# A change to a kernel

A Trainium2 kernel in raw Bass. Each change is traced through the code before it is run; then its result is given, and at the end why.

## The inputs

From the reference program:

~~~python
D_MODEL = 1024
BATCH = 1
SEQ = 256
DEPTH = 2
MEM_TOKENS = 256
GRID_W = 64
A_HEADS = 4
A_HEAD_DIM = D_MODEL // 8
A_WIDTH = A_HEADS * A_HEAD_DIM
A_CONV = 5
A_CHUNK = 128
B_HEADS = 8
B_HEAD_DIM = D_MODEL // 16
B_WIDTH = B_HEADS * B_HEAD_DIM
NA_ROWS = 8
NA_COLS = 16
C_HEADS = 8
C_HEAD_DIM = D_MODEL // 16
C_WIDTH = C_HEADS * 2 * C_HEAD_DIM
Q_BLOCK = 128
X_HEADS = 4
X_HEAD_DIM = D_MODEL // X_HEADS
FFN_HIDDEN = -(-8 * D_MODEL // (3 * 256)) * 256
ROPE_THETA = 10000.0
LN_EPS = 1e-5
DEEPNORM_ALPHA = (2 * DEPTH) ** 0.25
DEEPNORM_BETA = (8 * DEPTH) ** -0.25
N_EVEN = (DEPTH + 1) // 2
N_ODD = DEPTH // 2
EVEN_IN = 4 * A_WIDTH + 4 * A_HEADS + 3 * B_WIDTH
STATE_NEG = -1e30
CTX_LEN = 256
HEAD_DIM = 64
GROUP_W = D_MODEL // 4
N_HEADS = GROUP_W // HEAD_DIM
N_KV_HEADS = N_HEADS // 2
GQ = N_HEADS // N_KV_HEADS
KV_W = N_KV_HEADS * HEAD_DIM
IN_W = 5 * GROUP_W + 2 * (GROUP_W + 2 * KV_W)
SHORT_CONV = 3
CONF_CONV = 31
WINDOW = 128
N_EXPERTS = 16
EPS = 1e-6
def setup_inputs(seed=0):
    out = dict(first_inputs(seed))
    for name, value in second_inputs(seed + 1).items():
        if name != "x":
            out[name + "_2"] = value
    return out
def setup_inputs(seed=0):
    import zlib
    import numpy as np
    out = dict(_drawn_inputs(seed))
    spreads = {}
    factors = {'even_rpb': 8.0,
     'odd_lambda': 7.376,
     'odd_subln_g': 7.491,
     'ada_b_2': 3.68,
     'norm1_g_2': 8.0,
     'norm2_g_2': 45.183,
     'conv_b_b_2': 64.0,
     'conv_ln_g_2': 200.0,
     'conv_ln_b_2': 200.0,
     'sink_2': 8.0,
     'q_norm_g_2': 189.024,
     'k_norm_g_2': 64.0,
     'final_g_2': 200.0,
     'conv_b_w_2': 3.478}
    for name, (base, spread) in spreads.items():
        noise = np.random.default_rng([zlib.crc32(name.encode()), seed]).standard_normal(out[name].shape)
        drawn = base * np.exp(spread * noise) if base else spread * noise
        out[name] = __import__('jax').numpy.asarray(drawn.astype(out[name].dtype))
    for name, factor in factors.items():
        out[name] = (out[name] * factor).astype(out[name].dtype)
    return out
~~~

## The kernel

This version passes the check below. Parts that the changes do not touch are left out, as marked.

~~~python
import math
from contextlib import ExitStack
import numpy as np
import concourse.bass as bass
from concourse import mybir
F32 = mybir.dt.float32
F32R = mybir.dt.float32r
ALU = mybir.AluOpType
ACT = mybir.ActivationFunctionType
AX = mybir.AxisListType
P = 128
D = 1024
KC = D // P
SEQ = 256
T2 = SEQ // P
DEPTH = 2
A_HEADS, A_CONV = 4, 5
B_HEADS = 8
GRID_W, NA_ROWS, NA_COLS = 64, 8, 16
# ... lines 20 to 22 left out
FFN = 2816
FC = FFN // P
ALPHA = (2 * DEPTH) ** 0.25
# ... lines 26 to 36 left out
UK, UN = 4, 512
RING = 12
# ... lines 39 to 48 left out
for _name, _n in (("ident", 128), ("rot32", 128), ("rot16", 128), ("blk64", 128), ("ones", 128), ("cos1", 256),
                  ("sin1", 256), ("cos2", 256), ("sin2", 256), ("mlmask", 1024), ("winmask", 512),
                  ("namask", 64), ("iota", 32), ("sel4", 512)):
    CONSTS[_name] = (_at, _n)
# ... lines 53 to 59 stand in the diff
          "aff", "top", "out_dma", "ab_in", "logit_max", "router_in", "u_in2", "uvar", "ssq2", "short", "ssq_act", "cleared")
def weight_plan(w):
    units = []
    def block(key, mat, n0, n1, kc=KC):
# ... lines 64 to 66 left out
    def matrix(key, mat, kc=KC):
# ... lines 68 to 79 left out
    for layer in range(DEPTH):
# ... lines 81 to 95 left out
    for layer in range(DEPTH):
# ... lines 97 to 109 left out
    def mark(self, kind, key, n=1):
        self.count[kind] = self.count.get(kind, 0) + n
        assert (kind, key) not in self.seen, (kind, key)
# ... lines 113 to 115 left out
def build(nc, w, out, table, stop=None):
# ... lines 117 to 121 left out
    unit_at, n = {}, 0
    for key, _ in units:
        unit_at[key] = n
        n += 1 if key[0] != "experts" else len(moe_units(key[1])) * (NE // experts_per_group(key[1]))
    with ExitStack() as ctx:
# ... lines 127 to 134 left out
        ring, ring_r = both("ring", [P, RING, UK, UN])
# ... lines 136 to 141 left out
        xT, xT_r = both("xT", [P, KC, 2 * SEQ])
        arena, arena_r = both("arena", [P, 15488])
        stats = sb("stats", [P, 4, 2, 6])
        mv = sb("mv", [P, 4, 2])
        std = sb("std", [P, 4])
        rstd = sb("rstd", [P, 4])
# ... lines 148 to 151 left out
        bank = [ctx.enter_context(nc.psum_tensor(f"bank{i}", [P, 512], F32)) for i in range(8)]
        def aff_of(seqs):
            return aff[:, :, 0:seqs, 0:NE].rearrange("p t s e -> p s t e")
        def con(name):
            at, n = CONSTS[name]
            return const[:, at:at + n]
        def col(name, i=0, n=1):
            return cols[:, COLS[name][0] + i:COLS[name][0] + i + n]
        def area(at, *shape, of=arena):
            n = int(np.prod(shape))
            v = of[:, at:at + n]
            if len(shape) == 1:
                return v
            names = "abcd"[:len(shape)]
            return v.rearrange(f"p ({' '.join(names)}) -> p {' '.join(names)}", **dict(zip(names, shape)))
        ident = con("ident")
        decay = [area(1024, 2, 2, 256), area(3072, 2, 2, 256)]
        nab = area(4096, T2, B_HEADS, 256)
        ln_row = area(4096, 2, D)
# ... lines 171 to 183 left out
        qT = area(8192, 8, SEQ)
        kT = area(10240, 8, SEQ)
# ... lines 186 to 192 stand in the diff
        g2, g3 = (x[0:4, t, :].rearrange("p (s k) -> p s k", k=SEQ) for t in (2, 3))
        g_in, g_forget, g_c, g_tmp = g2[:, 0:2], g2[:, 2:4], g3[:, 0:2], g3[:, 2:4]
# ... lines 195 to 235 left out
        S = {k: sem(k) for k in EVENTS}
# ... lines 237 to 239 left out
        bank_full = [sem(f"bank_full{i}") for i in range(8)]
# ... lines 241 to 244 left out
        dve_step = sem("dve_step")
        act_step = sem("act_step")
        pool_step = sem("pool_step")
        def signal(kind, key, n=1):
            marks.mark(kind, key, n)
            return S[kind], n
        def after(kind, key):
            return S[kind], marks.value(kind, key)
        def slot_of(u):
            if u < first2:
                return RAW_AT + u % RAW_SLOTS, raw_in[u % RAW_SLOTS], 16 * (u // RAW_SLOTS + 1)
            v = u - first2
            return v % RING, ring_in[v % RING], 16 * (v // RING + 1)
        def wide_of(slot):
            return ring[:, slot].rearrange("p a b -> p (a b)").rearrange("p (c n) -> p c n", c=2)
        def hi_of(u):
            return ring_r[:, HI_AT + place[u] % HI_SLOTS]
        def hid_T(c):
            return (hT_hi[0][:, c] if c < 16 else hT_hi[1][:, c - 16]), hT_lo[:, c]
        fills, filled, halves_read = {}, [0] * 8, [0]
        last_fill, last_reader, last_out = [None], {}, {}
        def full(key):
            b, n = fills[key]
            return bank_full[b], n
        def freed(key):
            return bank_free[fills[key][0]], 1
        def bank_of(key):
            return bank[fills[key][0]]
# ... lines 273 to 317 left out
        def _(pe):
            def open_bank(key, b):
                fills[key] = (b, filled[b] + 1)
                if filled[b]:
                    pe.wait_ge(bank_free[b], filled[b])
                filled[b] += 1
                return bank[b]
            dense = [0]
# ... lines 326 to 331 stand in the diff
                return ring[:, slot]
            def w_block(key, kc=KC):
                halves = [weights(key + (h,)) for h in range(-(-kc // UK))]
                return lambda c: halves[c // UK][:, c % UK]
            def filled_now(key):
                b, n = fills[key]
                last_fill[0] = (bank_full[b], n)
                return bank_full[b], 1
            def read(key, n):
                for h in range(n):
# ... lines 342 to 349 stand in the diff
                pe.matmul(dst, w_lo, v_hi, start=False, stop=False)
                return pe.matmul(dst, w_hi, v_lo, start=False, stop=last)
            def half_through(key, h, mm):
# ... lines 353 to 367 stand in the diff
                            mm.then_inc(*filled_now(key + ("out", j)))
# ... lines 369 to 388 stand in the diff
                    b = dense_bank(key + ("out", t))
                    for c in range(KC):
                        mm = pe.matmul(b[:, :], src(c, t), wb(c), start=(c == 0), stop=(c == KC - 1))
                    mm.then_inc(*filled_now(key + ("out", t)))
                read(key, 2)
            def to_T(key, rows, tiles):
                for t in tiles:
                    for h in range(2):
                        b = dense_bank(key + (t, h))
                        for c in range(4):
                            mm = pe.transpose(b[:, P * c:P * c + P], rows(t)[:, (4 * h + c) * P:(4 * h + c + 1) * P], ident)
                        mm.then_inc(*filled_now(key + (t, h)))
            def x_parts(c):
                return x_hi[:, c], x_lo[:, c]
            def m_parts(c):
                return m_hi[:, c], m_lo[:, c]
            def y_parts(c):
                return x_hi[:, c], y1_lo[:, c]
            def scores(u):
                parts = 1 if u["keys"] == 256 else 2
                for part in range(parts):
# ... lines 410 to 417 left out
                    mm.then_inc(bank_full[fills[("s",) + u["key"] + (part,)][0]], 1)
# ... lines 419 to 476 left out
            mm.then_inc(bank_full[7], 1)
            def mlstm_scores(h):
# ... lines 479 to 482 left out
                mm.then_inc(bank_full[6], 1)
                if h == 0:
                    pe.wait_ge(*after("silu", 7))
# ... lines 486 to 488 left out
                mm.then_inc(bank_full[4 + h % 2], 1)
# ... lines 490 to 502 left out
                turn(u)
                values(u)
# ... lines 505 to 517 stand in the diff
                    b = bank_of(key)
                else:
                    b = open_bank(key, 5 + g) if g else dense_bank(key)
                ws = [weights(key + (h, j)) for j in range(4)]
                for k in range(UK):
# ... lines 523 to 527 left out
                else:
                    mm.then_inc(*filled_now(key))
                for j in range(4):
                    last_reader[unit_at[key + (h, j)]] = last_fill[0] if h else (half_read, halves_read[0])
            def ada_T(l, g):
# ... lines 533 to 536 left out
                mm.then_inc(*filled_now(("modsT", l, g)))
            out_proj(("even_out",))
            for layer in range(DEPTH):
                if layer == 1:
                    pe.wait_ge(*after("xT", (2, T2 - 1, 1)))
                    for b in range(4):
                        project_T(("odd_in", b), x_parts)
                        for j in range(2):
                            for m in range(2):
                                c = 4 * b + 2 * j + m
                                pe.wait_ge(*after("proj", ("raw", c)))
                                r = open_bank(("rot", c), 4 + c % 2)
                                pe.matmul(r[:, 0:SEQ], con("rot32"), raw[:, c % 2, :], start=True, stop=True)\
                                  .then_inc(bank_full[4 + c % 2], 1)
                    for b in (4, 5):
                        project_rows(("odd_in", b), x_parts)
                    pe.wait_ge(*after("rope_out", 15))
                    pe.wait_ge(*after("proj", ("odd_in", 5, "out", 1)))
                    def diff_scores(u):
                        for m in range(2):
                            h = u["n"]
                            b = open_bank(("s",) + u["key"] + (m,), (4, 2)[h % 2] + m)
                            for t in range(2):
                                mm = pe.matmul(b[:, 256 * t:256 * t + 256], half(qT, h, m)[:, t * P:t * P + P],
                                               half(kT, h, m), start=True, stop=True)
                            mm.then_inc(*filled_now(("s",) + u["key"] + (m,)))
                    def square_sums(u):
                        pe.wait_ge(*after("ssq", u["n"]))
                        b = open_bank(("ss", u["n"]), u["n"] % 2)
                        pe.matmul(b[:, 0:SEQ], con("ones"), raw[:, u["n"] % 2, :], start=True, stop=True)\
                          .then_inc(*filled_now(("ss", u["n"])))
# ... lines 568 to 578 left out
                    pe.wait_ge(*after("y_lo", ("diff", C_HEADS - 1)))
                    out_proj(("odd_out",))
                n0 = 3 * layer
# ... lines 582 to 590 stand in the diff
                    project_T(("mem_q", layer, b), x_parts)
                if layer == 0:
                    pe.wait_ge(*after("sc_silu", 0))
                ada_rows(layer, 0, 0)
                pe.wait_ge(*after("proj", ("mem_q", layer, 1, "out", 1)))
# ... lines 596 to 600 left out
                pe.wait_ge(*after("xT", (n0 + 1, T2 - 1, 1)))
                for b in range(-(-FFN // UN)):
                    width = min(UN, FFN - b * UN)
                    project_T(("gate", layer, b), x_parts, width)
                    project_T(("up", layer, b), x_parts, width)
                    if b < 4:
# ... lines 607 to 615 stand in the diff
                return
            for layer in range(DEPTH):
                seqs = 2 if layer == 0 else 1
                n_tok = SEQ * seqs
                tiles = range(2 * seqs)
                def gate_rows_of(kind):
                    for s in range(seqs):
                        pe.wait_ge(*after("diag", (layer, kind, s)))
                        for h in range(2):
                            b = dense_bank(("gbc", layer, kind, s, h))
                            pe.matmul(b[:, :], con("ones"), diag[:, 4 * h:4 * h + 4, :].rearrange("p a b -> p (a b)"),
                                      start=True, stop=True).then_inc(*filled_now(("gbc", layer, kind, s, h)))
                def hidden_T(kind, ts, use=None):
                    for t in ts:
                        pe.wait_ge(*after("xhat", (layer, kind, t)))
                    for c in range(KC):
# ... lines 632 to 634 left out
                        mm.then_inc(*filled_now(("h", layer, kind, c)))
                        if use and c >= 3:
                            use(c - 3)
                    if use:
                        for c in range(KC - 3, KC):
                            mm = use(c)
                        mm.then_inc(*filled_now(("logits", layer)))
                hidden_T(0, range(4))
                pe.wait_ge(*after("hT", (layer, 0, KC - 2)))
                pe.wait_ge(*after("hT_odd", (layer, 0, KC - 1)))
# ... lines 645 to 751 left out
                def product(i, bi, dst, src):
# ... lines 753 to 807 left out
        def _(sp):
# ... lines 809 to 822 left out
            for key, view in units:
# ... lines 824 to 858 left out
                elif before is not None:
                    sp.wait_ge(*last_reader[before])
                sp.dma_start(ring[:, slot, 0:view.shape[1], 0:view.shape[2]], view).then_inc(loaded, 16)
                u += 1
            for t in range(T2):
                sp.wait_ge(*after("x_ready", (5 if stop else "final", t)))
# ... lines 865 to 867 left out
        def _(pool):
# ... lines 869 to 873 left out
            def norm_rows_in(i):
                if i == 0:
                    pool.wait_ge(*after("oT", ("na", B_HEADS - 1)))
                else:
                    for t in range(T2):
                        pool.wait_ge(*after("x_ready", (i - 1, t)))
                for k, name in enumerate(("ln_g", "ln_b")):
                    pool.dma_start(ln_row[:, k, :], w[name][i // 3, i % 3].partition_broadcast(P))\
                        .then_inc(*signal("ln_row_in", (i, k), 16))
            def place_of(*key):
                return place[unit_at[key]] + HI_SLOTS - 1
            at = {place_of("even_out", 0, 0): 0, place_of("mem_q", 0, 0, 0): 1, place_of("gate", 0, 0, 0): 2,
                  place_of("odd_in", 0, 0): 3, place_of("mem_q", 1, 0, 0): 4, place_of("gate", 1, 0, 0): 5}
            for i, u in enumerate(split_units):
# ... lines 888 to 894 stand in the diff
                                       w["rpb_windows"][:, :, ROWS - 1 - r:2 * ROWS - 1 - r, :]).then_inc(*signal("nab_in", r, 16))
                if i in at:
# ... lines 897 to 902 left out
            for t in range(T2):
                pool.wait_ge(*after("x_ready", (4, t)))
            pool.dma_start(x[:, 2:4, :], w["ctx_2"][0].rearrange("(t p) d -> p t d", p=P)).then_inc(*signal("ctx_in", 0, 16))
            steps = [0]
            def link(ins):
                steps[0] += 1
                ins.then_inc(pool_step, 1)
                pool.wait_ge(pool_step, steps[0])
# ... lines 911 to 917 left out
            for layer in range(DEPTH):
# ... lines 919 to 921 left out
                if layer == 1:
                    pool.wait_ge(*after("x2", (0, 1, 3)))
# ... lines 924 to 944 left out
        def _(act):
            steps = [0]
            def link(ins):
                steps[0] += 1
                ins.then_inc(act_step, 1)
                act.wait_ge(act_step, steps[0])
            split, hold = [0], [len(split_units)]
            def split_through(n):
                while split[0] < min(n + 1, hold[0]):
                    i = split[0]
                    u = split_units[i]
                    kc, n_col = units[u][1].shape[1:]
# ... lines 957 to 962 left out
            def follow(block_key, last=True):
                h = 0
                while block_key + (h,) in unit_at:
                    more = block_key + (h + 1,) in unit_at
                    if more or last:
                        split_through(place[unit_at[block_key + (h,)]] + HI_SLOTS)
                    h += 1
            def evac(key, dst, func=ACT.Copy):
# ... lines 971 to 975 left out
                src = bank_of(key)[:, 0:int(np.prod(dst.shape[1:]))]
                if len(dst.shape) == 3:
                    src = src.rearrange("p (a b) -> p a b", a=dst.shape[1])
# ... lines 979 to 982 left out
            def done(kind, key):
                act.sem_inc(*signal(kind, key))
            def to_T(key, event, dst, t):
                for h in range(2):
                    act.wait_ge(*full(key + (h,)))
                    act.activation(dst[:, 4 * h:4 * h + 4, t * P:t * P + P], bank_of(key + (h,))[:, :].rearrange("p (a b) -> p a b", a=4),
                                   ACT.Copy).then_inc(*signal("xT_hi", event + (h,)))
# ... lines 990 to 1004 left out
            def exps(u, scale_in=True):
                parts = 1 if u["keys"] == 256 else 2
# ... lines 1007 to 1010 left out
                for t in range(2):
                    if u["bias"] is None:
                        key = ("s",) + u["key"] + (0 if parts == 1 else t,)
                        act.wait_ge(*full(key))
                        src = bank_of(key)[:, 0:512] if parts == 2 else bank_of(key)[:, 256 * t:256 * t + 256]
                        scale = u["scale"]
                    else:
                        src, scale = pr[:, t, :], 1.0
# ... lines 1019 to 1070 left out
            for c in range(8):
                act.wait_ge(*after("conv", c))
                act.activation(qkT[:, c, :], qkT[:, c, :], ACT.Silu).then_inc(*signal("silu", c))
# ... lines 1074 to 1097 left out
            for layer in range(DEPTH):
                if layer == 1:
                    act.wait_ge(*after("lam_sums", 0))
                    link(act.activation(lam[:, 2:4], lam[:, 0:2], ACT.Exp))
                    done("lam_exps", 0)
                    for b in range(4):
                        for j in range(2):
                            for m in range(2):
                                c = 4 * b + 2 * j + m
                                if m == 0:
                                    follow(("odd_in", b), last=False)
                                    act.wait_ge(*full(("odd_in", b, "out", j)))
                                if c >= 2:
                                    act.wait_ge(*after("rope_out", c - 2))
                                else:
# ... lines 1113 to 1119 stand in the diff
                            evac(("odd_in", b, "out", t), v_rows[:, t, 512 * (b - 4):512 * (b - 4) + 512])
                            done("proj", ("odd_in", b, "out", t))
                    def diff_exps(u):
                        act.wait_ge(*after("nmax", u["key"]))
                        for m in range(2):
# ... lines 1125 to 1129 left out
                            act.sem_inc(*freed(key))
                        done("probs_exp", u["key"])
                    def diff_out(u):
# ... lines 1133 to 1138 left out
                        act.sem_inc(*freed(key))
# ... lines 1140 to 1148 left out
                    act.activation(dvar, dvar, ACT.Sqrt).then_inc(*signal("rstd", "diff"))
# ... lines 1150 to 1181 left out
                for k in range(FC // 2):
# ... lines 1183 to 1189 left out
                    act.sem_inc(*freed(key))
                    done("silu", (layer, k))
                    if key == last_out[key[:-2]]:
                        follow(("gate", layer, b))
                        follow(("up", layer, b))
                        for i in range(2 * b, k + 1):
# ... lines 1196 to 1202 stand in the diff
                                act.wait_ge(*full(("modsT", layer, 0)))
                            elif layer:
                                act.wait_ge(*full(("modsT", 0, 1)))
# ... lines 1206 to 1211 left out
            def squares_of(layer, kind, ts):
                mine = scalar_tiles(layer, kind, ts)
                if (layer, kind) == (0, 0):
                    act.wait_ge(*after("ctx_in", 0))
                    act.wait_ge(*after("var", (5, T2 - 1)))
                for t in mine:
                    if (layer, kind, t) == (0, 0, 0):
                        act.wait_ge(*after("x_ready", (5, 0)))
                    if kind == 1:
                        act.wait_ge(*after("x2", (layer, 0, t)))
                    elif layer:
                        act.wait_ge(*after("x2", (0 if layer == 1 else DEPTH - 1, 1, t)))
                    ins = act.activation(xhat[:, t, :], x[:, t, :], ACT.Square, accum_out=mv[:, t, 0:1])
                ins.then_inc(*signal("ssq_act", (layer, kind)))
            for layer in range(DEPTH):
# ... lines 1227 to 1301 left out
                act.activation(std[:, 0:len(tiles)], mv[:, 0:len(tiles), 1], ACT.Sqrt).then_inc(*signal("rstd", ("u", layer)))
# ... lines 1303 to 1317 left out
                with act.Fori(0, NE // G) as i:
                    for nb in range(2):
                        act.wait_ge(m["quarters"], 12 * i + 4)
                        act.activation(moe_silu[:, nb, :], bank[nb][:, :], ACT.Silu).then_inc(m["silu"], 1)
                    act.wait_ge(m["g_full"], i + 1)
                    n = P * len(tiles)
                    act.activation(moe_g[:, 0:n], bank[4][:, 0:n], ACT.Copy).then_inc(m["g_sb"], 1)
                    for nb in range(2):
                        act.wait_ge(m["ht_full"], 2 * i + nb + 1)
                        act.activation(moe_hT[:, 4 * nb:4 * nb + 4, :].rearrange("p a b -> p (a b)"), bank[4 + nb][:, :], ACT.Copy)\
                           .then_inc(m["ht_sb"], 1)
                    for nb in range(2):
                        act.wait_ge(m["quarters"], 12 * i + 12)
                        act.activation(moe_y[:, 512 * nb:512 * nb + 512], bank[4 + nb][:, :], ACT.Copy).then_inc(m["y_sb"], 1)
            squares_of("final", 0, range(T2))
            act.wait_ge(*after("ssq2", ("final", 0)))
            act.activation(std[:, 0:2], mv[:, 0:2, 1], ACT.Sqrt).then_inc(*signal("rstd", "final"))
        @block.vector
        def _(dve):
            steps = [0]
            def link(ins):
                steps[0] += 1
                ins.then_inc(dve_step, 1)
                dve.wait_ge(dve_step, steps[0])
            def done(kind, key):
                dve.sem_inc(*signal(kind, key))
            def drop(key):
                dve.sem_inc(*freed(key))
            def ada_T(l, g):
                key = ("modsT", l, g)
                dve.wait_ge(*full(key))
                src = bank_of(key)[:, :].rearrange("p (q j r) -> p j q r", q=4, j=4)[:, :, :, 0:2]
                at = COLS["ada_b"][0] + 48 * l + 16 * g
                bias = cols[:, at:at + 16].rearrange("p (j q) -> p j q", j=4).unsqueeze(3).to_broadcast([P, 4, 4, 2])
# ... lines 1352 to 1376 stand in the diff
                    src = bank_of(key + (h,))[:, :].rearrange("p (a b) -> p a b", a=4)
                    at = (slice(None), slice(4 * h, 4 * h + 4), slice(t * P, t * P + P))
                    link(dve.tensor_tensor(lo[at], src, hi[at], ALU.subtract))
                    drop(key + (h,))
# ... lines 1381 to 1384 left out
            def maxima(u):
                parts = 1 if u["keys"] == 256 else 2
# ... lines 1387 to 1389 left out
                for part in range(parts):
# ... lines 1391 to 1393 left out
                    src = bank_of(key)[:, :].rearrange("p (t k) -> p t k", k=u["keys"])
                    if u["bias"] is not None:
# ... lines 1396 to 1400 left out
                        src = pr[:, ts, :]
# ... lines 1402 to 1419 left out
            def output(u, gate=None):
                key = ("o",) + u["key"]
                dve.wait_ge(*full(key))
                for i, (y, p0) in enumerate(u["y"]):
                    src = bank_of(key)[p0:p0 + y.shape[0], 256 * i:256 * i + 256]
                    if gate is not None:
                        link(dve.tensor_tensor(y, src, gate, ALU.mult))
                        src = y
                    if u["parts"] is not None:
                        hi, lo = u["parts"][i]
# ... lines 1430 to 1446 left out
            def gates():
                dve.wait_ge(*after("gate_b_in", 0))
                dve.wait_ge(*after("xT", ("mem", T2 - 1, 1)))
                for kind, dst in ((0, g_in), (1, g_forget)):
                    dve.wait_ge(*full(("gates", kind)))
                    src = bank_of(("gates", kind))[0:4, :].rearrange("p (d k) -> p d k", d=2)
# ... lines 1453 to 1456 left out
                dve.scalar_tensor_tensor(g_tmp, g_forget, -1.0, g_forget, ALU.mult, ALU.max).then_inc(*signal("gate_abs", 0))
                dve.wait_ge(*after("gate_exp", 0))
                dve.tensor_scalar(g_tmp, g_tmp, 1.0, None, ALU.add).then_inc(*signal("gate_ln1", 0))
# ... lines 1460 to 1486 left out
                link(dve.tensor_scalar(qkT[:, c, :], qk_pad[:, c, 0:SEQ], col("conv", c), None, ALU.mult))
                for j in range(1, A_CONV):
                    ins = dve.scalar_tensor_tensor(qkT[:, c, :], qk_pad[:, c, j:j + SEQ], col("conv", 8 * j + c), qkT[:, c, :],
                                                   ALU.mult, ALU.add)
# ... lines 1491 to 1534 left out
            dve.wait_ge(*after("proj", "a_o"))
# ... lines 1536 to 1551 left out
            for layer in range(DEPTH):
                n0 = 3 * layer
                if layer == 1:
# ... lines 1555 to 1559 left out
                    link(ins)
                    done("lam_sums", 0)
                    dve.wait_ge(*after("lam_exps", 0))
                    link(dve.tensor_tensor(lam[:, 4:5], lam[:, 3:4], lam[:, 2:3], ALU.subtract))
                    link(dve.tensor_scalar(lam[:, 5:6], lam[:, 4:5], -LAM_INIT, None, ALU.add))
                    link(dve.tensor_scalar(lam[:, 6:7], col("subln"), 1.0 - LAM_INIT, None, ALU.mult))
# ... lines 1566 to 1576 stand in the diff
                            key = ("s",) + u["key"] + (k,)
                            dve.wait_ge(*full(key))
                            link(dve.tensor_reduce(small[:, m, 12 + 2 * k:14 + 2 * k],
                                                   bank_of(key)[:, :].rearrange("p (t k) -> p t k", t=2), AX.X, ALU.max))
# ... lines 1581 to 1607 left out
                    dve.wait_ge(*after("rstd", "diff"))
# ... lines 1609 to 1612 left out
                    for h in range(C_HEADS):
                        dve.wait_ge(*after("y_hi", ("diff", h)))
                        dve.tensor_tensor(y1_lo[:, h], y1T[:, h, :], x_hi[:, h], ALU.subtract).then_inc(*signal("y_lo", ("diff", h)))
# ... lines 1616 to 1618 left out
                residual_norm(n0 + 1, ("mem_o", layer))
                norm_T(n0 + 1)
                for k in range(FC // 2):
# ... lines 1622 to 1636 stand in the diff
                residual_norm(n0 + 2, ("down", layer))
                if layer == 0:
                    norm_T(n0 + 2)
# ... lines 1640 to 1652 left out
            def norm_rows(layer, kind, ts):
# ... lines 1654 to 1661 left out
                dve.wait_ge(*after("rstd", ("n2", layer, kind) if layer != "final" else "final"))
# ... lines 1663 to 1671 left out
            for layer in range(DEPTH):
# ... lines 1673 to 1750 left out
                for nb in range(2):
                    for t in tiles:
# ... lines 1753 to 1756 left out
                        xs = x[:, t, 512 * nb:512 * nb + 512]
# ... lines 1758 to 1813 left out
                def rows_in(i):
                    for h in range(2):
                        dve.wait_ge(m["xg_full"], 2 * i + h + 1)
                        for s in range(seqs):
                            shape = [P, 4, G, CAP]
                            src = bank[6 + h][:, :].rearrange("p (c e s k) -> p c e s k", c=4, e=G, s=seqs)[:, :, :, s, :]
                            tmp, dst = (v[:, 4 * h:4 * h + 4, :].rearrange("p c (e s k) -> p c e s k", e=G, s=seqs)[:, :, :, s, :] for v in (moe_tmp, moe_x))
# ... lines 1821 to 1855 left out
                    dve.tensor_tensor(x[:, t, :], x[:, t, :], a, ALU.add).then_inc(*signal("x2", (layer, 1, t)))
                dve.wait_ge(*after("x2", (layer, 1, tiles[-1])))
# ... lines 1858 to 1863 left out
def consts():
# ... lines 1865 to 1870 left out
    for name, r in (("rot32", 32), ("rot16", 16)):
        m = np.zeros((P, P), np.float32)
        lo = p[(p // r) % 2 == 0]
# ... lines 1874 to 1894 left out
    kc = np.arange(GRID_W)[None]
# ... lines 1896 to 1902 left out
def layout(a):
# ... lines 1904 to 1907 left out
    parts = {
# ... lines 1909 to 1937 left out
~~~

## The check

Each version is built for the chip and then run in the instruction-level simulator with its race detector on. The run must end, and the outputs must be finite and agree with the reference within bounds. A version can fail by a data race, a semaphore race, a deadlock, NaN or inf, wrong values, a read of memory that it has not written, or a refusal by the build. The simulator fills memory that was never written with NaN and refuses most reads of bytes that still belong to an earlier tile. The race detector takes semaphore waits and drains, with what follows from them, as order. Queue order serves between TensorE's matmuls and transposes, except in the row-tile case below; on another engine it does not order a compute instruction's write after an earlier compute instruction's read, whatever the distance. It also counts as data races, when nothing orders them, two engines on one PSUM bank and 32-partition quadrant, reads included; two matmuls from different row tiles of one tiling mode into one bank and quadrant; and two Pool instructions in which different Q7 cores both read or both write the same 16 partitions, the cores being counted from each operand's start partition. A wait on an engine's compute instruction covers its earlier compute instructions. Most reads of SBUF or PSUM bytes last written under another tensor's name are refused, padding included.

## Change 1, to the kernel above

~~~diff
--- before.py
+++ after.py
@@ -53,7 +53,7 @@
     _at += _n
 NCONST = _at
 EVENTS = ("const_in", "ident_in", "cols_in", "gate_b_in", "gate_w_in", "sink_in", "x_in", "mem_in", "ctx_in", "nab_in", "ln_row_in", "final_row_in", "xT", "proj",
-          "var", "rstd", "x_ready", "x2", "conv", "silu", "gate_abs", "gate_exp", "gate_ln1", "gate_ln",
+          "var", "rstd", "x_ready", "x_half", "x2", "conv", "silu", "gate_abs", "gate_exp", "gate_ln1", "gate_ln",
           "gate_rows", "gate_cols", "decay", "decay_exp", "nmax", "probs", "probs_exp",
           "probsT", "oT", "rope_out", "sq", "rms", "hid", "lam_in", "lam_sums", "lam_exps", "zero", "ssq", "sc_silu",
           "mods_rows", "mods", "diag", "gates_bc", "u_in", "uconv", "u_norm", "yb", "xhat", "hT", "hT_odd", "aff_exp", "w_hi", "w_lo", "xT_hi", "y_hi", "y_lo", "h_full", "h_hi", "gate_w_hi",
@@ -186,7 +186,6 @@
         v_rows = area(12288, T2, D)
         raw = area(14336, 2, SEQ)
         rcos = area(14848, 2, SEQ)
-        hT = area(8192, FC, SEQ)
         hT_lo = area(8192, FC, SEQ, of=arena_r)
         hT_hi = [area(0, 16, SEQ, of=arena_r), area(6144, FC - 16, SEQ, of=arena_r)]
         hsilu = area(13824, 2, 512)
@@ -326,6 +325,10 @@
             def dense_bank(key):
                 dense[0] += 1
                 return open_bank(key, dense[0] % 4)
+            side = [0]
+            def side_bank(key):
+                side[0] += 1
+                return open_bank(key, 4 + side[0] % 4)
             def weights(key):
                 slot, loaded, n = slot_of(unit_at[key])
                 pe.wait_ge(loaded, n)
@@ -342,8 +345,9 @@
                     last_reader[unit_at[key + (h,)]] = last_fill[0]
             def split_weights(key, h):
                 u = unit_at[key + (h,)]
-                pe.wait_ge(*after("w_lo", u))
-                return hi_of(u), ring_r[:, slot_of(u)[0]]
+                return u, hi_of(u), ring_r[:, slot_of(u)[0]]
+            def chunk_split(u, c):
+                pe.wait_ge(*after("w_lo", (u, c)))
             def passes(dst, w_parts, x_parts, first, last):
                 (w_hi, w_lo), (v_hi, v_lo) = w_parts, x_parts
                 pe.matmul(dst, w_hi, v_hi, start=first, stop=False)
@@ -353,15 +357,17 @@
                 halves_read[0] += 1
                 last_reader[unit_at[key + (h,)]] = (half_read, halves_read[0])
                 mm.then_inc(half_read, 1)
-            def project_T(key, src, width=512):
-                out_banks = [dense_bank(key + ("out", j)) for j in range(width // 256)]
+            def project_T(key, src, width=512, new_bank=dense_bank):
+                out_banks = [new_bank(key + ("out", j)) for j in range(width // 256)]
                 last_out[key] = key + ("out", len(out_banks) - 1)
                 for h in range(2):
-                    hi, lo = split_weights(key, h)
+                    u, hi, lo = split_weights(key, h)
                     for j, b in enumerate(out_banks):
                         for m in range(2):
                             c0 = (2 * j + m) * P
                             for c in range(UK):
+                                if j == m == 0:
+                                    chunk_split(u, c)
                                 mm = passes(b[:, SEQ * m:SEQ * m + SEQ], (hi[:, c, c0:c0 + P], lo[:, c, c0:c0 + P]), src(UK * h + c),
                                             h == m == c == 0, h == m == 1 and c == UK - 1)
                         if h == 1:
@@ -369,20 +375,34 @@
                     if h == 0:
                         half_through(key, 0, mm)
                 last_reader[unit_at[key + (1,)]] = last_fill[0]
-            def project_rows(key, src, kc=KC):
-                out_banks = [dense_bank(key + ("out", t)) for t in range(T2)]
+            def project_rows(key, src, kc=KC, new_bank=dense_bank, ready=None):
+                out_banks = [new_bank(key + ("out", t)) for t in range(T2)]
                 last_out[key] = key + ("out", T2 - 1)
-                for h in range(-(-kc // UK)):
-                    hi, lo = split_weights(key, h)
-                    for t, b in enumerate(out_banks):
-                        for c in range(UK * h, min(UK * h + UK, kc)):
-                            mm = passes(b[:, :], tuple(v[:, t * P:t * P + P] for v in src(c)), (hi[:, c - UK * h], lo[:, c - UK * h]),
-                                        c == 0, c == kc - 1)
-                        if c == kc - 1:
-                            mm.then_inc(*filled_now(key + ("out", t)))
-                    if c < kc - 1:
-                        half_through(key, h, mm)
-                last_reader[unit_at[key + (h,)]] = last_fill[0]
+                n_units = -(-kc // UK)
+                parts = {}
+                def unit_through(h, t):
+                    if t == 0:
+                        parts[h] = split_weights(key, h)
+                    u, hi, lo = parts[h]
+                    for c in range(UK * h, min(UK * h + UK, kc)):
+                        if t == 0:
+                            if ready:
+                                ready(c)
+                            chunk_split(u, c - UK * h)
+                        mm = passes(out_banks[t][:, :], tuple(v[:, t * P:t * P + P] for v in src(c)), (hi[:, c - UK * h], lo[:, c - UK * h]),
+                                    c == 0, c == kc - 1)
+                    return mm
+                for h in range(n_units - 2):
+                    for t in range(T2):
+                        mm = unit_through(h, t)
+                    half_through(key, h, mm)
+                for t in range(T2):
+                    for h in (n_units - 2, n_units - 1):
+                        mm = unit_through(h, t)
+                        if h == n_units - 2 and t == T2 - 1:
+                            half_through(key, h, mm)
+                    mm.then_inc(*filled_now(key + ("out", t)))
+                last_reader[unit_at[key + (n_units - 1,)]] = last_fill[0]
             def project_rows2(key, src, tiles):
                 wb = w_block(key)
                 for t in tiles:
@@ -505,13 +525,17 @@
             pe.wait_ge(*after("proj", ("even_in", 6, "out", 1)))
             attend(na_units)
             pe.wait_ge(*after("oT", ("na", B_HEADS - 1)))
-            def out_proj(key, kc=KC, src=y_parts):
+            def out_proj(key, kc=KC, src=y_parts, ready=None):
                 for nb in range(2):
-                    project_rows(key + (nb,), src, kc)
+                    project_rows(key + (nb,), src, kc, ready=ready if nb == 0 else None)
             def norm_T(i):
                 for t in range(T2):
-                    pe.wait_ge(*after("x_ready", (i, t)))
-                    to_T(("xT", i), lambda t: x[:, t, :], [t])
+                    for h in range(2):
+                        pe.wait_ge(*after("x_ready" if h else "x_half", (i, t)))
+                        b = side_bank(("xT", i, t, h))
+                        for c in range(4):
+                            mm = pe.transpose(b[:, P * c:P * c + P], x[:, t, (4 * h + c) * P:(4 * h + c + 1) * P], ident)
+                        mm.then_inc(*filled_now(("xT", i, t, h)))
             def ada_rows(l, g, h):
                 key = ("ada", l, g)
                 if h == 1:
@@ -582,9 +606,9 @@
                 if layer == 0:
                     pe.wait_ge(*after("xT", ("mem", T2 - 1, 1)))
                 for b in range(2):
-                    project_T(("mem_kv", layer, b), m_parts)
+                    project_T(("mem_kv", layer, b), m_parts, new_bank=side_bank)
                 for b in range(2, 4):
-                    project_rows(("mem_kv", layer, b), m_parts)
+                    project_rows(("mem_kv", layer, b), m_parts, new_bank=side_bank)
                 norm_T(n0)
                 pe.wait_ge(*after("xT", (n0, T2 - 1, 1)))
                 for b in range(2):
@@ -607,9 +631,11 @@
                         ada_rows(layer, 1 + b // 2, b % 2)
                     if b in (0, 2):
                         ada_T(layer, b // 2)
-                pe.wait_ge(*after("hid", (layer, FC // 2 - 1)))
                 ada_T(layer, 2)
-                out_proj(("down", layer), FC, hid_T)
+                def hidden_ready(c):
+                    if c % 2 == 0:
+                        pe.wait_ge(*after("hid", (layer, c // 2)))
+                out_proj(("down", layer), FC, hid_T, hidden_ready)
                 if layer == 0:
                     norm_T(n0 + 2)
             if stop:
@@ -888,7 +914,8 @@
                 kc, n = units[u][1].shape[1:]
                 whole, lo = (r[:, slot_of(u)[0], 0:kc, 0:n] for r in (ring, ring_r))
                 pool.wait_ge(*after("w_hi", u))
-                pool.tensor_tensor(lo, whole, hi_of(u)[:, 0:kc, 0:n], ALU.subtract).then_inc(*signal("w_lo", u))
+                for c in range(kc):
+                    pool.tensor_tensor(lo[:, c], whole[:, c], hi_of(u)[:, c, 0:n], ALU.subtract).then_inc(*signal("w_lo", (u, c)))
                 if i == HI_SLOTS:
                     for r in range(ROWS):
                         pool.dma_start(nab[64 * (r % 2):64 * (r % 2) + 64, r // 2, :, :].rearrange("p h (i k) -> p h i k", k=GRID_W),
@@ -1113,7 +1140,6 @@
                                     act.wait_ge(*after("lam_sums", 0))
                                 link(act.activation(raw[:, c % 2, :], bank_of(("odd_in", b, "out", j))[:, 256 * m:256 * m + 256], ACT.Copy))
                                 done("proj", ("raw", c))
-                            act.sem_inc(*freed(("odd_in", b, "out", j)))
                         follow(("odd_in", b))
                     for b in (4, 5):
                         for t in range(T2):
@@ -1196,7 +1222,8 @@
                             act.wait_ge(*after("h_full", (layer, i)))
                             c = 2 * i
                             hi = hT_hi[0][:, c:c + 2] if c < 16 else hT_hi[1][:, c - 16:c - 14]
-                            act.activation(hi, hT[:, c:c + 2, :], ACT.Copy).then_inc(*signal("h_hi", (layer, i)))
+                            product = bank_of(("up", layer, i // 2, "out", i % 2))[:, :].rearrange("p (a b) -> p a b", a=2)
+                            act.activation(hi, product, ACT.Copy).then_inc(*signal("h_hi", (layer, i)))
                         if b in (1, 3):
                             g = 1 + b // 2
                             if g == 2:
@@ -1352,25 +1379,41 @@
                 dst = mods_all[:, l, 16 * g:16 * g + 16, :].rearrange("p (j q) s -> p j q s", j=4)
                 link(dve.tensor_tensor(dst, src, bias, ALU.add))
                 drop(key)
+            def step(ins):
+                steps[0] += 1
+                ins.then_inc(dve_step, 1)
+                return steps[0]
             def residual_norm(i, key):
-                for nb in range(2):
-                    for t in range(T2):
-                        k = key + (nb, "out", t)
-                        dve.wait_ge(*full(k))
-                        xs = x[:, t, 512 * nb:512 * nb + 512]
-                        link(dve.scalar_tensor_tensor(xs, xs, ALPHA, bank_of(k)[:, :], ALU.mult, ALU.add))
-                        drop(k)
-                        link(dve.bn_stats(stats[:, t, nb, :], xs))
+                def add_up(nb, t):
+                    k = key + (nb, "out", t)
+                    dve.wait_ge(*full(k))
+                    xs, b = x[:, t, 512 * nb:512 * nb + 512], bank_of(k)[:, :]
+                    link(dve.scalar_tensor_tensor(b, xs, ALPHA, b, ALU.mult, ALU.add))
+                    link(dve.bn_stats(stats[:, t, nb, :], b))
                 for t in range(T2):
+                    add_up(0, t)
+                for t in range(T2):
+                    add_up(1, t)
                     link(dve.bn_aggr(mv[:, t, :], stats[:, t, :, :].rearrange("p a b -> p (a b)")))
                     dve.tensor_scalar(mv[:, t, 1:2], mv[:, t, 1:2], LN_EPS, None, ALU.add).then_inc(*signal("var", (i, t)))
-                for t in range(T2):
+                    if t == 0:
+                        dve.wait_ge(*after("ln_row_in", (i, 1)))
+                    centred = []
+                    for nb in range(2):
+                        b = bank_of(key + (nb, "out", t))[:, :]
+                        centred.append(step(dve.scalar_tensor_tensor(b, b, mv[:, t, 0:1], ln_row[:, 0, 512 * nb:512 * nb + 512],
+                                                                     ALU.subtract, ALU.mult)))
                     dve.wait_ge(*after("rstd", (i, t)))
                     link(dve.reciprocal(rstd[:, t:t + 1], std[:, t:t + 1]))
-                    link(dve.tensor_scalar(x[:, t, :], x[:, t, :], mv[:, t, 0:1], rstd[:, t:t + 1], ALU.subtract, ALU.mult))
-                    dve.wait_ge(*after("ln_row_in", (i, 1)))
-                    link(dve.tensor_tensor(x[:, t, :], x[:, t, :], ln_row[:, 0, :], ALU.mult))
-                    dve.tensor_tensor(x[:, t, :], x[:, t, :], ln_row[:, 1, :], ALU.add).then_inc(*signal("x_ready", (i, t)))
+                    for nb in range(2):
+                        dve.wait_ge(dve_step, centred[nb])
+                        k = key + (nb, "out", t)
+                        dve.scalar_tensor_tensor(x[:, t, 512 * nb:512 * nb + 512], bank_of(k)[:, :], rstd[:, t:t + 1],
+                                                 ln_row[:, 1, 512 * nb:512 * nb + 512], ALU.mult, ALU.add)\
+                           .then_inc(*signal("x_ready" if nb else "x_half", (i, t)))
+                    dve.wait_ge(*after("x_ready", (i, t)))
+                    for nb in range(2):
+                        drop(key + (nb, "out", t))
             def rest_T(key, event, hi, lo, t):
                 for h in range(2):
                     dve.wait_ge(*after("xT_hi", event + (h,)))
@@ -1566,11 +1609,17 @@
                     for c in range(16):
                         dst = (qT if c < 8 else kT)[:, c % 8, :]
                         dve.wait_ge(*after("proj", ("raw", c)))
-                        dve.tensor_tensor(rcos[:, c % 2, :], raw[:, c % 2, :], con("cos1"), ALU.mult)
+                        own = ("odd_in", c // 4, "out", c // 2 % 2)
+                        turned_by = bank_of(("rot", c))[:, 0:SEQ]
+                        straight = step(dve.tensor_tensor(rcos[:, c % 2, :], bank_of(own)[:, 256 * (c % 2):256 * (c % 2) + 256], con("cos1"), ALU.mult))
                         dve.wait_ge(*full(("rot", c)))
-                        link(dve.tensor_tensor(dst, bank_of(("rot", c))[:, 0:SEQ], con("sin1"), ALU.mult))
+                        link(dve.tensor_tensor(turned_by, turned_by, con("sin1"), ALU.mult))
+                        if c % 2:
+                            drop(own)
+                        dve.wait_ge(dve_step, straight)
+                        link(dve.tensor_tensor(dst, turned_by, rcos[:, c % 2, :], ALU.add))
                         drop(("rot", c))
-                        dve.tensor_tensor(dst, dst, rcos[:, c % 2, :], ALU.add).then_inc(*signal("rope_out", c))
+                        done("rope_out", c)
                     def diff_maxima(u):
                         m = u["n"] % 2
                         for k in range(2):
@@ -1622,15 +1671,17 @@
                     key = ("up", layer, k // 2, "out", k % 2)
                     dve.wait_ge(*after("silu", (layer, k)))
                     dve.wait_ge(*full(key))
-                    link(dve.tensor_tensor(hT[:, 2 * k:2 * k + 2, :].rearrange("p a b -> p (a b)"), bank_of(key)[:, :], hsilu[:, k % 2, :], ALU.mult))
-                    drop(key)
+                    link(dve.tensor_tensor(bank_of(key)[:, :], bank_of(key)[:, :], hsilu[:, k % 2, :], ALU.mult))
                     done("h_full", (layer, k))
                     if key == last_out[key[:-2]]:
                         for i in range(k // 2 * 2, k + 1):
                             dve.wait_ge(*after("h_hi", (layer, i)))
                             hi = hT_hi[0][:, 2 * i:2 * i + 2] if i < 8 else hT_hi[1][:, 2 * i - 16:2 * i - 14]
-                            dve.tensor_tensor(hT_lo[:, 2 * i:2 * i + 2], hT[:, 2 * i:2 * i + 2, :], hi, ALU.subtract)\
-                               .then_inc(*signal("hid", (layer, i)))
+                            mine = ("up", layer, i // 2, "out", i % 2)
+                            link(dve.tensor_tensor(hT_lo[:, 2 * i:2 * i + 2], bank_of(mine)[:, :].rearrange("p (a b) -> p a b", a=2), hi,
+                                                   ALU.subtract))
+                            drop(mine)
+                            done("hid", (layer, i))
                         if k // 2 in (0, 2):
                             ada_T(layer, k // 4)
                 ada_T(layer, 2)
~~~

### Trace

1. Hunks in order.
- EVENTS gains "x_half", one more semaphore.
- `hT = area(8192, FC, SEQ)` goes; `hT_lo` on those bytes stays.
- `side_bank` rotates banks 4 to 7.
- `split_weights` no longer waits; `chunk_split` waits `w_lo` per (u, c).
- `project_T` takes `new_bank` and chunk waits.
- `project_rows` runs its last two units tile by tile, with a `ready` hook.
- `norm_T` moves to side banks and waits `x_half`, then `x_ready`.
- `mem_kv` outputs go to side banks.
- `down` waits `hid` chunk by chunk.
- Pool subtracts one chunk per instruction.
- ACT no longer frees the `odd_in` banks 0 to 3; it copies the FFN product from the `up` bank.
- DVE: `step` is new; `residual_norm` works in the out banks; rope reads the `odd_in` bank and turns in the rot bank; the FFN product stays in the `up` bank.

2. Chunk splits. Pool runs `for c in range(kc)` after `w_hi` of u, each chunk incrementing `w_lo`. In `project_T`, j == m == 0 waits for c = 0..3 before each first use, and later j, m reuse them. In `project_rows`, t == 0 does the same with `c - UK * h`. For `down`, kc = 22 gives 6 units; the last has c = 20, 21, hence local chunks 0 and 1, matching its kc of 2. Chunks are disjoint, so Pool's instructions do not overlap one another. The counts agree.

3. Does the new unit order lose a release? With kc = 8, n_units = 2: t=0 runs h0, h1; t=1 runs h0, `half_through(key, 0, mm)`, h1, then the fill. h0's last matmul is the one carrying `half_read`. With 6 units, h = 0..3 release as before, 4 after its t=1 share, 5 by `last_fill`. Units 4 and 5 must be split together, which needs two HI slots. HI_SLOTS and ACT's split lines are left out, though `project_T` already needs both halves of a block before its output fills. Nothing printed shows a stall.

4. Residual norm. `out_proj` opens four dense banks (two nb, two t), all held until `x_ready`. Does PE need a dense bank meanwhile? After `even_out` it goes to `mem_kv`, which is on side banks, and `norm_T` is on side banks too. Those four side banks are freed by evacuations that need no dense bank filled after these four. `mem_q` opens dense banks only after `xT`, which follows `x_ready`. No cycle shows.

5. Values in the same function: bank = ALPHA·x + out; stats from the bank; (bank − mean)·g in place; then ·rstd + b into x. This equals the old expression. The second pass waits `dve_step` for `centred[nb]`, and `link` on the reciprocal orders rstd. Each instruction has at most one PSUM tensor input, within the VectorE limit that the Trainium skill's PSUM page gives, and fp32 writes to PSUM are legal. `norm_T` h=0 reads columns 0..511, exactly what `x_half` covers. `drop` follows the wait on `x_ready`.

6. FFN. DVE multiplies in the `up` bank, linked, then `h_full`. ACT copies that bank after `h_full` (layer, i), and DVE reads it again only after `h_hi` (layer, i). For the pair k = 0, 1: while DVE subtracts i = 0, ACT is on i = 1, whose key is `("up", layer, 0, "out", 1)`, the other bank. Both engines never meet in one bank here. The last block (k = 10) has one output, and `range(10, 11)` fits. `drop(mine)` follows a linked read. `down` waits `hid` (c // 2) at each even c, covering c and c+1.

7. Rope, layer 1. ACT's printed loop for c = 4b + 2j + m waits the `odd_in` bank full only at m == 0; for c >= 2 it waits `rope_out` (c−2), otherwise `lam_sums`; then it copies `bank_of(("odd_in", b, "out", j))[:, 256*m:256*m+256]` into `raw[:, c % 2]`, linked, and signals `proj` ("raw", c). Both m of one j lie in one bank.

8. DVE for c waits `proj` ("raw", c), then reads `bank_of(own)[:, 256 * (c % 2):...]` with `own = ("odd_in", c // 4, "out", c // 2 % 2)`. For c = 0, own is (b 0, out 0), and for c = 1 it is the same. Is DVE's read for c = 0 ordered with ACT's copy for c = 1?
- ACT c = 0: copy of columns 0..255, signal raw 0.
- ACT c = 1: wait `lam_sums`, already past, then copy of columns 256..511 of that bank.
- DVE c = 0: wait raw 0, read columns 0..255 of that bank.
ACT's second copy waits for nothing that DVE does after raw 0, and DVE waits for nothing from raw 1 until its own c = 1. The two accesses are unordered.

9. Does the steady state close it? c = 2: ACT waits `rope_out` 0, copies, signals raw 2. c = 3: ACT waits `rope_out` 1, which DVE signals before it begins c = 2. DVE's c = 2 read waits only raw 2. So ACT's copy for c = 3 and DVE's `straight` for c = 2 both follow raw 2, on one bank, all 128 partitions. c = 14 and 15 repeat it: ACT's c = 15 waits `rope_out` 13. The wait on `("rot", c)` comes after the `straight` multiply, so it does not help. The old line read `raw` in SBUF, so DVE never touched this bank.

10. Column halves differ, and both are reads. The Trainium skill's PSUM page counts reads against reads of one bank and quadrant by two engines as a collision, whatever the columns, and the check does the same. Eight pairs (even c, odd c) are exposed.

11. Remaining rope: `turned_by` is written in the rot bank after the fill and dropped after a linked read; ACT does not touch it. `drop(own)` at odd c comes after the linked turn, but `straight` for that c is waited for only after it: `dve_step` is awaited by `link` at a later count, which covers the earlier multiply. So the free is ordered after both reads; the freed bank is sound.

12. Weighing: layer 0 shows no printed fault. The unordered ACT and DVE reads of the `odd_in` bank hold for every even c and do not rest on hidden lines, since ACT's waits there are all printed. A hidden HI_SLOTS stall remains only a possibility. The forecast is a data race by PSUM bank conflict in layer 1's rope.

Verdict before the run: it fails with a data race (chance of passing: 4 in 100).

### Result

The version failed with a data race.

~~~text
PsumBankConflict: PSUM bank conflict (core 0): Activation READ(bank3) and the earlier DVE READ(bank3) both use PSUM bank 3, partitions 0-31, and nothing orders them: the earlier instruction is DVE instruction #342 and engine Activation is only synchronized with DVE instructions through #338.
Prior Instruction I-15095 : DVE TensorTensor wait:S[proj]>=12 out=[dt.float32@arena_set+14848:[[15488, 128], [1, 256]]] in=[dt.float32@bank3_set:[[512, 128], [1, 256]], dt.float32@const_set+640:[[3808, 128], [1, 256]]] op=AluOpType.mult  update:S[dve_step]++1
Current Instruction I-12483 : ACT Activation wait:S[lam_sums]>=1 out=[dt.float32@arena_set+14592:[[15488, 128], [1, 256]]] in=[dt.float32@bank3_set+256:[[512, 128], [1, 256]], 0, 1, 0] func=ActivationFunctionType.Copy  update:S[act_step]++1
~~~

## Trying a fix

Steps 8 to 10 found it. DVE #342, `S[proj]>=12`, reads bank3 from column 0 (`straight`, c = 0); Activation's `S[lam_sums]>=1` copy reads bank3+256 into arena+14592, `raw[:, 1]` (c = 1). DVE must wait for the odd copy, which keeps its direct bank read.

~~~diff
--- before.py
+++ after.py
@@ -1609,5 +1609,5 @@
                     for c in range(16):
                         dst = (qT if c < 8 else kT)[:, c % 8, :]
-                        dve.wait_ge(*after("proj", ("raw", c)))
+                        dve.wait_ge(*after("proj", ("raw", c | 1)))
                         own = ("odd_in", c // 4, "out", c // 2 % 2)
                         turned_by = bank_of(("rot", c))[:, 0:SEQ]
~~~

Each even c now waits for both ACT copies out of its bank, so every DVE read follows ACT's last one there; the odd c keeps its wait. The longer wait closes no cycle: ACT's odd c needs only `lam_sums` or `rope_out` c-2, which DVE signals before the pair. The run stopped in layer 1's rope, so later parts of layer 1, with their left-out lines, could still hide a second fault. Chance of passing: 88 in 100.

The patched version passed the check.

The run confirms the wait on `("raw", c | 1)` as a cure: each even c's multiply follows both copies out of its bank. It gives up the overlap of the even c's rope on DVE with the odd copy; the direct bank read stays. The layer 1 lines after the rope, unreached before, now pass too, though no run tested any other hunk alone, and the patched version was not run on a chip.

## Why change 1 failed

The deciding rule is in the check's text and on the Trainium skill's PSUM page: two engines on one bank and quadrant with no order between them conflict, reads and disjoint columns included. The page measured a ScalarE read with a VectorE read raising `PSUM_COLLISION`, mostly with wrong data, so on a chip this kernel would be open to that error and to wrong reads where the two accesses overlap in time. What protected these lines before was the multiply's source: it took its operand from `raw`. This kernel on a chip: not run.

The trace in hindsight. The forecast before the run was right. Step 8 named the reported pair and step 10 closed the column question. Of the eight even/odd pairs, the message reports the first; the other seven are shown by no run. Step 3's "Nothing printed shows a stall" rests on left-out split lines and HI_SLOTS, and step 4 rests on left-out evacuations. The patched version leaves those hunks unchanged and passes, which settles under this check the doubts on weight splits, norm banks, FFN banks and side banks.

To carry over. When a change moves one engine's read from an SBUF copy back to the PSUM bank it came from, check whether the copying engine still reads or writes that bank, on the same 32-partition quadrant, after its signal and with no order against the new read; disjoint columns and read-only access do not prevent the conflict.
